# Output projection units rescheduled: a third fast operand pair, DMA-made weight halves and residual seeding for the first half, with earlier opening weight tiles

A Trainium2 kernel in Tile, reviewed for correctness before it was run.

## The reference

~~~python
import math
import jax, jax.numpy as jnp
from jax import lax
import numpy as np
D_MODEL = 2048
BATCH = 1
SEQ = 256
DEPTH = 2
MIX_WIDTH = D_MODEL
GLA_HEADS = 8
GLA_DV = (MIX_WIDTH // 2) // GLA_HEADS
GLA_DK = GLA_DV // 2
GLA_GATE_RANK = 16
GLA_GATE_TAU = 16.0
GLA_CHUNK = 64
SB_HEADS = 8
SB_DH = (MIX_WIDTH // 2) // SB_HEADS
SB_BLOCK = 128
D_FF = 4 * D_MODEL
EPS = 1e-6
COL_SIZES = (
    GLA_HEADS * GLA_DK,
    GLA_HEADS * GLA_DK,
    GLA_HEADS * GLA_DV,
    GLA_HEADS * GLA_DV,
    GLA_GATE_RANK,
    SB_HEADS * SB_DH,
    SB_HEADS * SB_DH,
    SB_HEADS * SB_DH,
)
D_IN = sum(COL_SIZES)
COL_SPLITS = tuple(int(v) for v in np.cumsum(COL_SIZES)[:-1])
kernel_name = "hybrid_gla_stickbreaking_parallel_heads"
def rms_norm(x, g):
    xf = x.astype(jnp.float32)
    y = xf * lax.rsqrt(jnp.mean(xf * xf, axis=-1, keepdims=True) + EPS)
    return (y * g.astype(jnp.float32)).astype(x.dtype)
def split_heads(t, n_heads):
    b, s, _ = t.shape
    return t.reshape(b, s, n_heads, -1).transpose(0, 2, 1, 3)
def gla_chunked(q, k, v, log_a):
    b_, h_, t_, dk = q.shape
    dv = v.shape[-1]
    n = t_ // GLA_CHUNK
    f32 = jnp.float32
    q = q.astype(f32).reshape(b_, h_, n, GLA_CHUNK, dk) * (dk ** -0.5)
    k = k.astype(f32).reshape(b_, h_, n, GLA_CHUNK, dk)
    v = v.astype(f32).reshape(b_, h_, n, GLA_CHUNK, dv)
    g = log_a.astype(f32).reshape(b_, h_, n, GLA_CHUNK, dk)
    bcum = jnp.cumsum(g, axis=3)
    b_last = bcum[:, :, :, -1:, :]
    q_e = q * jnp.exp(bcum)
    k_e = k * jnp.exp(-bcum)
    causal = jnp.tril(jnp.ones((GLA_CHUNK, GLA_CHUNK), dtype=bool))
    scores = jnp.einsum('bhncd,bhnsd->bhncs', q_e, k_e)
    scores = jnp.where(causal, scores, 0.0)
    o_intra = jnp.einsum('bhncs,bhnse->bhnce', scores, v)
    k_dec = k * jnp.exp(b_last - bcum)
    u = jnp.einsum('bhncd,bhnce->bhnde', k_dec, v)
    decay = jnp.exp(b_last[:, :, :, 0, :])
    def step(state, inp):
        d, uu = inp
        return d[..., None] * state + uu, state
    s0 = jnp.zeros((b_, h_, dk, dv), f32)
    _, s_prev = lax.scan(step, s0, (jnp.moveaxis(decay, 2, 0), jnp.moveaxis(u, 2, 0)))
    s_prev = jnp.moveaxis(s_prev, 0, 2)
    o_inter = jnp.einsum('bhncd,bhnde->bhnce', q_e, s_prev)
    return (o_intra + o_inter).reshape(b_, h_, t_, dv)
def stick_breaking_attention(q, k, v):
    b_, h_, t_, d = q.shape
    n_blocks = t_ // SB_BLOCK
    qf = q.astype(jnp.float32)
    kf = k.astype(jnp.float32)
    vf = v.astype(jnp.float32)
    scale = 1.0 / math.sqrt(d)
    key_pos = jnp.arange(t_)
    def one_block(i):
        start = i * SB_BLOCK
        qb = lax.dynamic_slice_in_dim(qf, start, SB_BLOCK, axis=2)
        z = jnp.einsum('bhqd,bhkd->bhqk', qb, kf) * scale
        q_pos = start + jnp.arange(SB_BLOCK)
        mask = key_pos[None, :] < q_pos[:, None]
        log_beta = jax.nn.log_sigmoid(z)
        log_1m = jnp.where(mask, jax.nn.log_sigmoid(-z), 0.0)
        suffix = lax.cumsum(log_1m, axis=3, reverse=True) - log_1m
        a = jnp.where(mask, jnp.exp(log_beta + suffix), 0.0)
        return jnp.einsum('bhqk,bhkd->bhqd', a, vf)
    out = lax.map(one_block, jnp.arange(n_blocks))
    return jnp.moveaxis(out, 0, 2).reshape(b_, h_, t_, d)
def hybrid_layer(x, attn_norm, w_in, w_gate_up, b_gate, gla_out_norm,
                 sb_q_norm, sb_k_norm, sb_out_norm, w_o, mlp_norm, w_up, w_down):
    b_, s_, _ = x.shape
    h = rms_norm(x, attn_norm)
    proj = jnp.einsum('bsd,de->bse', h, w_in)
    g_q, g_k, g_v, g_gate, g_lr, s_q, s_k, s_v = jnp.split(proj, COL_SPLITS, axis=-1)
    gate_logits = jnp.einsum('bsr,re->bse', g_lr, w_gate_up) + b_gate
    log_a = jax.nn.log_sigmoid(gate_logits.astype(jnp.float32)) / GLA_GATE_TAU
    o_gla = gla_chunked(split_heads(g_q, GLA_HEADS), split_heads(g_k, GLA_HEADS),
                        split_heads(g_v, GLA_HEADS), split_heads(log_a, GLA_HEADS))
    o_gla = rms_norm(o_gla.transpose(0, 2, 1, 3), gla_out_norm).astype(x.dtype)
    o_gla = o_gla * jax.nn.silu(g_gate.reshape(b_, s_, GLA_HEADS, GLA_DV))
    o_gla = o_gla.reshape(b_, s_, GLA_HEADS * GLA_DV)
    sq = rms_norm(split_heads(s_q, SB_HEADS), sb_q_norm)
    sk = rms_norm(split_heads(s_k, SB_HEADS), sb_k_norm)
    o_sb = stick_breaking_attention(sq, sk, split_heads(s_v, SB_HEADS))
    o_sb = rms_norm(o_sb.transpose(0, 2, 1, 3), sb_out_norm).astype(x.dtype)
    o_sb = o_sb.reshape(b_, s_, SB_HEADS * SB_DH)
    mixed = jnp.concatenate([o_gla, o_sb], axis=-1)
    x = x + jnp.einsum('bse,ed->bsd', mixed, w_o)
    hm = rms_norm(x, mlp_norm)
    up = jnp.square(jax.nn.relu(jnp.einsum('bsd,df->bsf', hm, w_up)))
    return x + jnp.einsum('bsf,fd->bsd', up, w_down)
def setup_inputs(seed: int = 0) -> dict:
    key = jax.random.key(seed)
    ks = jax.random.split(key, 16)
    f32 = jnp.float32
    nrm = lambda k, shape, s: jax.random.normal(k, shape, f32) * s
    gain = lambda k, shape: 1.0 + 0.02 * jax.random.normal(k, shape, f32)
    return {
        "x": jax.random.normal(ks[0], (BATCH, SEQ, D_MODEL), f32),
        "attn_norm": gain(ks[1], (DEPTH, D_MODEL)),
        "w_in": nrm(ks[2], (DEPTH, D_MODEL, D_IN), D_MODEL ** -0.5),
        "w_gate_up": nrm(ks[3], (DEPTH, GLA_GATE_RANK, GLA_HEADS * GLA_DK), GLA_GATE_RANK ** -0.5),
        "b_gate": nrm(ks[4], (DEPTH, GLA_HEADS * GLA_DK), 0.1),
        "gla_out_norm": gain(ks[5], (DEPTH, GLA_DV)),
        "sb_q_norm": gain(ks[6], (DEPTH, SB_DH)),
        "sb_k_norm": gain(ks[7], (DEPTH, SB_DH)),
        "sb_out_norm": gain(ks[8], (DEPTH, SB_DH)),
        "w_o": nrm(ks[9], (DEPTH, MIX_WIDTH, D_MODEL), MIX_WIDTH ** -0.5),
        "mlp_norm": gain(ks[10], (DEPTH, D_MODEL)),
        "w_up": nrm(ks[11], (DEPTH, D_MODEL, D_FF), D_MODEL ** -0.5),
        "w_down": nrm(ks[12], (DEPTH, D_FF, D_MODEL), D_FF ** -0.5),
    }
def reference(x, attn_norm, w_in, w_gate_up, b_gate, gla_out_norm, sb_q_norm,
              sb_k_norm, sb_out_norm, w_o, mlp_norm, w_up, w_down):
    for l in range(DEPTH):
        x = hybrid_layer(x, attn_norm[l], w_in[l], w_gate_up[l], b_gate[l], gla_out_norm[l],
                         sb_q_norm[l], sb_k_norm[l], sb_out_norm[l], w_o[l],
                         mlp_norm[l], w_up[l], w_down[l])
    return x
_drawn_inputs = setup_inputs
def setup_inputs(seed=0):
    import zlib
    import numpy as np
    out = dict(_drawn_inputs(seed))
    spreads = {}
    factors = {'b_gate': 2.973,
     'gla_out_norm': 6.064,
     'sb_q_norm': 7.746,
     'sb_k_norm': 8.0,
     'sb_out_norm': 3.82}
    for name, (base, spread) in spreads.items():
        noise = np.random.default_rng([zlib.crc32(name.encode()), seed]).standard_normal(out[name].shape)
        drawn = base * np.exp(spread * noise) if base else spread * noise
        out[name] = __import__('jax').numpy.asarray(drawn.astype(out[name].dtype))
    for name, factor in factors.items():
        out[name] = (out[name] * factor).astype(out[name].dtype)
    return out
~~~

## The kernel before

This version passed the check below.

Parts that the change does not touch are left out, as marked.

~~~python
import heapq
import math
from contextlib import ExitStack, nullcontext
import concourse.bass as bass
import concourse.tile as tile
from concourse import mybir
from concourse._compat import with_exitstack
from concourse.masks import make_identity
F32 = mybir.dt.float32
F32R = mybir.dt.float32r
BF16 = mybir.dt.bfloat16
AF = mybir.ActivationFunctionType
ALU = mybir.AluOpType
AX = mybir.AxisListType
P = 128
EPS = 1e-6
WARM0, WARM1 = 8, 13
T2 = 5
FAST = (1, 3, 5, 6)
EACH = [0, 0, 1, 1, 1, 1, 2, 3, 3, 3, 3, 2, 5, 5, 5, 5, 4, 6, 6, 6, 6, 4, 7, 7], FAST, (2, 4)
FEWER = [0, 0, 1, 1, 1, 1, 2, 3, 3, 3, 3, 2, 5, 5, 4, 6, 6, 6, 6, 4, 7, 7], (1, 3, 6), (2, 4)
FAST_OF = {"sxh": (0, 1, 3, 5, 6), "sx": FAST}
TWO_WAYS = (("sxh", 0),)
O0 = [4, 4, 5, 5, 6, 6, 7, 7, 0, 0, 0, 0, 1, 1, 1, 1, 2, 2, 3, 3], (0, 1), ()
O1 = [4, 4, 5, 5, 6, 6, 0, 0, 0, 0, 7, 7, 1, 1, 1, 1, 2, 2, 3, 3], (0, 1), ()
SEEDED = (("down", 0), ("down", 1), ("o", 1))
MORE = [0, 0, 0, 0, 2, 1, 1, 1, 1, 2, 3, 3, 3, 3, 4, 5, 5, 5, 5, 4, 6, 6, 6, 6, 7, 7], (0, 1, 3, 5, 6), (2, 4)
OWN = {("up", 0): MORE, ("up", 0, 0): EACH}
CAST, AHEAD_BY = 3, 1
RING, LOWS, ADDS, RAWS = 5, 4, 2, 3
BIG = ("up", "down", "iv", "ik", "iq")
DEPTH = 2
D = 2048
T = 256
NT = T // P
KT = D // P
DFF = 4 * D
H = 8
DK = 64
DV = 128
CHUNK = 64
RANK = 16
GATE_TAU = 16.0
NEG = -1e30
C_GQ, C_GK, C_GV, C_GG = 0, 512, 1024, 2048
C_LR = 3072
C_SQ, C_SK, C_SV = 3088, 4112, 5136
AHEAD = {"iv": C_SV, "ik": C_SK, "iq": C_GQ}
class Plan:
    GAP = 0.06
    class Piece:
        def __init__(self, engine, length, fn, deps, lag, take, sure, give):
            self.engine, self.length, self.fn, self.lag = engine, length, fn, lag
            self.take, self.sure, self.give = take, sure, give
            self.deps = deps
            self.users = []
            self.after = []
    def __init__(self):
        self.pieces = []
# ... lines 60 to 65 left out
    def run(self):
# ... lines 67 to 86 left out
        line = {e: [p for p in self.pieces if p.engine == e] for e in ("PE", "SP", "POOL")}
        free = dict.fromkeys(("PE", "SP", "POOL", "DVE", "ACT"), 0.0)
        left = {p: len(p.deps) for p in self.pieces}
        at = dict.fromkeys(self.pieces, 0.0)
# ... lines 91 to 98 left out
        while events:
# ... lines 100 to 102 left out
            if p is not None:
# ... lines 104 to 107 left out
                count += 1
            for e in free:
                if free[e] > now + 1e-9:
                    continue
                if e in ready:
# ... lines 113 to 127 left out
                order.append(p)
                free[e] = now + p.length
                heapq.heappush(events, (free[e], count, None, p.give))
                count += 1
                for u in p.users:
                    at[u] = max(
                        at[u], free[e] + p.lag + (0.0 if u.engine == e else self.GAP)
                    )
                    left[u] -= 1
# ... lines 137 to 140 left out
        for p in order:
            if p.fn:
                p.fn()
        return max(free.values())
@with_exitstack
def trunk_kernel(
# ... lines 147 to 162 left out
):
    nc = tc.nc
    PSUM = bass.MemoryType.PSUM
# ... lines 166 to 169 left out
    cpool = ctx.enter_context(tc.tile_pool(name="const", bufs=1, side="right"))
    xpool = ctx.enter_context(tc.tile_pool(name="resid", bufs=1, side="right"))
    apool = ctx.enter_context(tc.tile_pool(name="acts", bufs=17))
    ppool = ctx.enter_context(tc.tile_pool(name="parts", bufs=4))
    wpool = ctx.enter_context(tc.tile_pool(name="weights", bufs=3, side="right"))
    tpool = ctx.enter_context(tc.tile_pool(name="temps", bufs=2, side="right"))
    spool = ctx.enter_context(tc.tile_pool(name="stats", bufs=6, side="right"))
    pools = {}
    scopes = {}
    def open_scope(space, **want):
# ... lines 180 to 182 left out
        for key, bufs in want.items():
            pools[key] = es.enter_context(
                tc.tile_pool(
# ... lines 186 to 190 left out
    def act_tile(dt, shape=(P, 4, T)):
        return apool.tile(list(shape), dt, tag="act", name=nm("act"))
    def ps_tile():
        return pools["ps"].tile([P, 512], F32, tag="ps", name=nm("ps"))
    def acc_tile():
        return pools["acc"].tile([P, 2, 512], F32, tag="acc", name=nm("acc"))
    MLP = ("whi5", "dlo", "sxh", "sx", "ts", "raw2", "chi", "sxk", "sxhk")
    ATT = ("wg", "ident16", "mask16", "tri", "nones", "gmask", "reset", "v4", "lr", "lrT", "ha", "hh", "hl", "hA", "on", "dec", "S", "kdz", "row", "bc", "eg")
    MANUAL = {mybir.EngineType.PE, mybir.EngineType.DVE, mybir.EngineType.Activation}
    def tmp(tag, shape, dt=F32, bufs=2):
        pool = pools["att"] if tag in ATT else pools["mlp"] if tag in MLP else tpool
        return pool.tile(list(shape), dt, tag=tag, name=nm(tag), bufs=bufs)
    def att_psum():
        open_scope("psum", acc=2, ps=4)
    def new_bank(m):
        return pools["m"].tile([P, 512], F32, tag=f"m{m}", name=nm(f"m{m}_"))
    unused = {}
    def mlp_psum(first):
        order = (1, 6, 5, 7) if first else (5, 7, 1, 6)
        open_scope("psum", m=1)
        unused.update((m, new_bank(m)) for m in (*order, 2, 4, 3, 8))
# ... lines 212 to 214 left out
    def stat(n):
        return spool.tile([P, n], F32, tag=f"st{n}", name=nm("st"))
# ... lines 217 to 219 left out
    ident = cpool.tile([P, P], F32, name="ident")
# ... lines 221 to 263 left out
    NA = KT * DEPTH
    NB = NA + 4 * DEPTH
    graw = {}
    gcol = [cpool.tile([P, NA], F32, name="gcol_a"), cpool.tile([P, NB], F32, name="gcol_b")]
# ... lines 268 to 290 left out
    gqk = cpool.tile([P, DEPTH], F32, name="gqk")
# ... lines 292 to 303 left out
    xb = [xpool.tile([P, NT, 512], F32, name=f"xb{n}") for n in range(4)]
# ... lines 305 to 453 left out
    def new_ssq():
        return spool.tile([P, NT, 4], F32, tag="ssq", name=nm("ssq"), bufs=2)
# ... lines 456 to 468 left out
    def weight_parts(w2d, r0, c0, kt, width, fine=False, halves=1, order=lambda k: None):
        full = 2048 // kt
        raw = wpool.tile([P, kt, full], F32, tag="raw", name=nm("raw"))
# ... lines 472 to 475 left out
        for s in range(2):
            hk = kt // 2
            hi = ppool.tile([P, hk, full], F32R, tag="whi", name=nm("whi"), bufs=4)
            lo = ppool.tile([P, hk, full], F32R, tag="wlo", name=nm("wlo"), bufs=4)
# ... lines 480 to 605 left out
    def sb_scores(qT, kT, h):
# ... lines 607 to 622 left out
        W = 3 * T
# ... lines 624 to 635 left out
    def sb_weights(za, zb, sph, spl):
# ... lines 637 to 646 left out
        A = tmp("hA", [P, 3 * T], bufs=1)
# ... lines 648 to 688 left out
    def layer_units(l):
        units = []
        if l >= 0:
            units = [("g", 0, 0), ("o", 0, 0), ("o", 0, 1)]
            units += [(k, q, n2) for q in range(4) for k in ("up", "down") for n2 in range(2)]
        if l + 1 < DEPTH:
            units += [(kind, 0, 0) for kind in AHEAD]
        return units
    natural = {}
    def ordered(l, units, hT, rst, ug, gates_t, mixed=None, ons=None):
# ... lines 699 to 701 left out
        open_scope("sbuf", mlp=1)
        hm = Operand()
        ssq = new_ssq()
        ssq2 = new_ssq()
        plan = Plan()
        add = plan.add
        MM, TR, V2, V1, A2, A1 = 0.227, 0.108, 1.15, 0.61, 1.0, 0.55
        LAND = 7.0
        ADD = 6.0
# ... lines 711 to 714 left out
        def unit_order(u):
            kind, q, n2 = units[u]
            if kind == "g":
                return [i // 2 for i in range(8)], (), ()
            if kind == "o":
                return (O0, O1)[n2]
            if u and units[u - 1][0] == "down" and kind == "iv":
                return FEWER
            return OWN.get((kind, n2, q), OWN.get((kind, n2), EACH))
        def added(u, j):
            return j in unit_order(u)[2]
# ... lines 726 to 732 left out
        banks = {}
        free = {}
        whi, wlo, dlo, raws = [], [], [], []
        up, done = {}, {}
        x_done = {}
        before = [add("PE", 12 * MM, None) for _ in range(RING)]
        for p in before:
            whi.append([p])
        wlo.extend([p] for p in before[-LOWS:])
        gate_done = {}
        def copy_first(tt):
            nc.scalar.activation(
# ... lines 745 to 749 left out
        def squares(n, ss):
            return add(
                "ACT", 2 * A1, lambda: norm_squares(n, ss), x_done[n], take=1, sure=1, give=1
            )
        def norm_end(sq, ss):
# ... lines 755 to 763 left out
        if l < 0:
            rst, rst_done = norm_end(before[-1:], ssq_first)
            st["rst"] = rst
        for tt in range(NT):
            gate_done[0, tt] = add(
                "ACT", A1, lambda tt=tt: copy_first(tt), before[-2], gate_done.get((0, 0))
            )
        def made(f, got, tag_fast, first):
            box = []
            def part(k):
                if not box:
                    box.extend(f())
                box[k]()
            e = first
            if tag_fast:
                e = add("DVE", 1.25, lambda: part(0), first, take=1, sure=1 + got)
            b = add("ACT", A1 * (2 if tag_fast else 1), lambda: part(1), e)
            return add(
                "DVE", 1.1 if tag_fast else V1, lambda: part(2), b,
                give=tag_fast + got,
            )
        def turned(n, h2, m, op, key, ll, sums=False):
            turn, high, low, scaled = operand_parts(op, n, h2, key, ll, lambda: bank(m))
            i = 2 * n + h2
            a = add("PE", 4 * TR, turn, x_done[n], free[m])
            if sums and i in (FAST if op is hT else FAST_OF["sxh"]):
                box = []
                b = add("ACT", A1, lambda: box.append(scaled()), a, take=1)
                free[m] = [b]
                return made(
                    lambda: forms(op, i, box[0], None if op is hT else "sxh"), True, True, b
                )
            b = add("ACT", A1, high, a)
            c = add("DVE", 1.0, low, b)
            free[m] = [b, c]
            return c
        def weights(u, i):
            kind, q, n2 = units[u]
            if kind == "g":
                src = wl[4 * i * P : (4 * i + 4) * P, C_GG + 512 : C_GG + 1024]
            elif kind == "o":
                src = w_o[l][2 * i * P : (2 * i + 2) * P, n2 * 1024 : (n2 + 1) * 1024]
            elif kind == "up":
                c0 = q * 2048 + n2 * 1024
                src = w_up[l][2 * i * P : (2 * i + 2) * P, c0 : c0 + 1024]
            elif kind in AHEAD:
                c0 = AHEAD[kind]
                src = wn[2 * i * P : (2 * i + 2) * P, c0 : c0 + 1024]
            else:
                r0 = q * 2048 + 2 * i * P
                src = w_down[l][r0 : r0 + 2 * P, n2 * 1024 : (n2 + 1) * 1024]
            return src.rearrange("(k p) n -> p k n", p=P)
        def load(u, i):
            box = []
            x = len(raws)
            def fn():
                if x % RAWS >= 3:
                    box.append(tmp("raw2", [P, 2, 1024], bufs=RAWS - 3))
                else:
                    box.append(wpool.tile([P, 2, 1024], F32, tag="raw", name=nm("raw")))
# ... lines 824 to 829 left out
            if x >= RAWS:
                piece.after = raws[x - RAWS]
            raws.append(readers)
            return (lambda: box[0]), piece, readers
        def by_columns(u, i):
            order = unit_order(u)[0]
            return added(u, i) and i in (order[0], order[-1])
        def high_tile():
            if RING > 4 and len(whi) % RING == 0:
                return lambda: tmp("whi5", [P, 2, 512], F32R, bufs=1)
            return lambda: ppool.tile([P, 2, 512], F32R, tag="whi", name=nm("whi"), bufs=4)
        def rounded(u, j, s):
            box = {}
            sl = slice(s * 512, (s + 1) * 512)
            src = weights(u, j)[:, :, sl] if by_columns(u, j) else weights(u, j)[:, s : s + 1, :]
            def flat(key):
                t = box[key].rearrange("p c n -> p (c n)")
                return t.rearrange("p (k n) -> p k n", k=src.shape[1])
            def held_tile():
                box["h"] = tmp("chi", [P, 2, 512], F32R, bufs=CAST)
                nc.scalar.activation(box["h"][:, 0, :1], ident[:, :1], AF.Copy)
            def high():
                if "h" not in box:
                    box["h"] = tmp("chi", [P, 2, 512], F32R, bufs=CAST)
                nc.gpsimd.dma_start(flat("h"), src)
            def negated():
                box["l"] = tmp("dlo", [P, 2, 512], F32R, bufs=ADDS)
                nc.scalar.activation(box["l"], f32(box["h"]), AF.Copy, scale=-1.0)
            def add_weights():
                nc.gpsimd.dma_start(flat("l"), src, accum_op=ALU.add)
            users = [[], []]
            first = None
            if l < 0 and len(chi) < CAST:
                first = add("ACT", 0.2, held_tile, gate_done[0, 0])
            h = add(
                "POOL", 1.0, high, first, chi[-CAST] if len(chi) >= CAST else [],
                started[u - 1] if u else [], lag=LAND,
            )
            chi.append(users[0])
            if len(late) >= AHEAD_BY:
                late.pop(0)()
            got = [box, h, None, users]
            def rest():
                m = add("ACT", A2, negated, h, dlo[-ADDS] if len(dlo) >= ADDS else [])
                dlo.append(users[1])
                got[2] = add("POOL", 1.0, add_weights, m, lag=ADD)
            late.append(rest)
            return got
        def parts(src, readers, deps, n=2):
            box = {}
            new_high = high_tile()
            def high():
                box["h"] = new_high()
                nc.scalar.activation(box["h"][:, :n], src(), AF.Copy)
            def low():
                box["l"] = ppool.tile([P, 2, 512], F32R, tag="wlo", name=nm("wlo"), bufs=LOWS)
                nc.vector.tensor_tensor(
                    box["l"][:, :n], src(), f32(box["h"][:, :n]), ALU.subtract
                )
            h = add("ACT", A2 if n == 2 else A1, high, deps, whi[-RING], last.get("h"))
            whi.append([])
            lo = add("DVE", V2 if n == 2 else V1, low, h, wlo[-LOWS], last.get("l"))
            last["l"] = lo
            wlo.append([])
            whi[-1].append(lo)
            readers.append(lo)
            last["h"] = h
            readers.append(h)
            return box, h, lo, [whi[-1], wlo[-1]]
        last = {}
        sums13 = []
        chi, late, made_halves, started = [], [], {}, {}
        every = [
            (u, k, j, order[:k].count(j))
            for u in range(len(units))
            for order, _, by_dma in [unit_order(u)]
            for k, j in enumerate(order) if j in by_dma
        ]
        def halves(u, k):
            at = [e[:2] for e in every].index((u, k))
            for v, i, j, s in every[: at + AHEAD_BY + 1]:
                if (v, i) not in made_halves:
                    made_halves[v, i] = rounded(v, j, s)
            if at + AHEAD_BY >= len(every):
                while late:
                    late.pop(0)()
            return made_halves[u, k]
        def added_steps(u, j):
            kind, q, _ = units[u]
            op = {"up": hm, "down": up.get(q)}.get(kind, hT)
            def blk(k, tt):
                sl = slice(tt * P, (tt + 1) * P)
                return lambda: (op.t[j][:, k, 0, sl], op.t[j][:, k, 1, sl])
            for s in range(2):
                if by_columns(u, j):
                    prods = [
                        (m, [(blk(k, tt), k) for k in range(2)])
                        for tt, m in enumerate(((2, 4), (3, 8))[s])
                    ]
                else:
                    prods = [
                        (m, [(blk(s, tt), c)])
                        for c, ms in enumerate(((2, 4), (3, 8)))
                        for tt, m in enumerate(ms)
                    ]
                yield prods
        def steps(u, j, is_fast, r, ld, readers):
            kind, q, _ = units[u]
            op = {"g": hT_now, "o": mixed, "up": hm, "down": up.get(q)}.get(kind, hT)
            def blk(k, tt, j=j):
                sl = slice(tt * P, (tt + 1) * P)
                return lambda: (op.t[j][:, k, 0, sl], op.t[j][:, k, 1, sl])
            if kind == "g":
                for s in range(2):
                    yield parts(
                        lambda s=s: r()[:, s, :].rearrange("p (c n) -> p c n", c=2),
                        readers, ld,
                    ), [(m, [(blk(k, tt, 2 * j + s), k) for k in range(2)])
                        for tt, m in enumerate((1, 6))]
                return
            kept = kind in AHEAD or ({"up": "sxh", "down": "sx"}.get(kind), j) in TWO_WAYS
            def ext(i):
                return lambda: (op.x[j][:, i, 0, :], op.x[j][:, i, 1, :])
# ... lines 953 to 961 left out
            def w(k, c):
                return lambda: r()[:, k, c * 512 : (c + 1) * 512]
            def first():
                box["13"] = tmp("ts", [P, 2, 512], bufs=1)
                ends = r().rearrange("p k (c n) -> p (k c) n", c=2)[:, ::3, :]
                combine(box["13"], ends, w(0, 1)().unsqueeze(1).to_broadcast([P, 2, 512]))
            box = {}
            t13 = add("DVE", V2, first, ld, sums13[-1] if sums13 else [])
            t2 = vector(w(0, 1), lambda: box["13"][:, 0, :], w(1, 1), t13)
            sums13.append([])
# ... lines 972 to 1001 left out
        def down_tail(u):
            n2 = units[u][2]
            x11, x21, x12, x22 = (
                (lambda ap=xb[2 * n2 + c][:, tt, :]: ap) for c in range(2) for tt in range(2)
            )
            box = {}
# ... lines 1008 to 1010 left out
                box["w"] = tmp("t2", [P, 512], bufs=T2)
                nc.scalar.activation(box["w"], banks[1], AF.Copy)
            def sums(p):
                c = add("ACT", A1, copy, p[1], take=1, sure=1)
                s = [
                    vector(x12, bk(5), x12, p[5]), vector(x22, bk(5), x22, p[5]),
                    vector(x11, bk(1), x11, p[1]),
                ]
                w = vector(dw, bk(6), dw, c, p[6], op=ALU.subtract)
                a = vector(x12, dw, x12, w, s[0])
                v = vector(dw, bk(7), dw, a, p[7])
                b = vector(x21, x21, dw, v, op=ALU.subtract)
                d = vector(x22, dw, x22, v, b, s[1])
                d.give = 1
                free.update({5: s[:2], 1: [c, s[2]], 6: [w], 7: [v]})
                box["s"] = (s[2], b, a, d)
            def half(c, p):
                got = []
                for tt, (m, dst) in enumerate((((2, x11), (4, x21)), ((3, x12), (8, x22)))[c]):
                    free[m] = [vector(dst, bk(m), dst, p[m])]
                    got += [*free[m], box["s"][2 * c + tt]]
                x_done[2 * n2 + c] = got
            return sums, half
        def seed(m, x):
            banks[m] = bank(m)
            nc.scalar.activation(banks[m], x(), AF.Copy)
        def seeded_tail(u):
            kind, q, n2 = units[u]
            end = kind == "down" and q == 3 and l + 1 == DEPTH
            x11, x21, x12, x22 = (
                (lambda ap=xb[2 * n2 + c][:, tt, :]: ap) for c in range(2) for tt in range(2)
            )
            seeds = {
                m: add("ACT", A1, lambda m=m, x=x: seed(m, x), free[m], x_done.get(2 * n2 + c))
                for m, x, c in ((2, x11, 0), (4, x21, 0), (3, x12, 1), (8, x22, 1))
            }
            box = {}
            def dw():
                return box["w"]
            def new_dw():
                box["w"] = tmp("t2", [P, 512], bufs=T2)
                combine(box["w"], banks[6], x11(), ALU.subtract)
            def sums(p):
                c = add(
                    "ACT", A1, lambda: nc.scalar.activation(x11(), banks[1], AF.Copy),
                    p[1], seeds[2],
                )
                w = add("DVE", V1, new_dw, c, p[6], take=1, sure=1)
                a = vector(x12, bk(5), dw, w, p[5], seeds[3])
                b = vector(dw, bk(7), dw, a, p[7])
                d = vector(x22, bk(5), dw, b, p[5], seeds[8])
                free.update({1: [c], 6: [w], 5: [a, d], 7: [b]})
                box["s"] = (c, b, a, d)
            def half(c, p):
                got = []
                for tt, (m, dst) in enumerate((((2, x11), (4, x21)), ((3, x12), (8, x22)))[c]):
                    def fn(m=m, dst=dst, tt=tt):
                        if m == 4:
                            combine(dst(), banks[m], dw(), ALU.subtract)
                        else:
                            combine(dst(), banks[m], dst())
                        if end:
                            n = 2 * n2 + c
                            nc.sync.dma_start(ov[:, tt, n * 512 : (n + 1) * 512], xb[n][:, tt, :])
                    before = [box["s"][2 * c + tt], seeds[m]] + [box["s"][3]] * (m == 4)
                    free[m] = [add("DVE", V1, fn, p[m], before, give=m == 4)]
                    got += free[m]
                x_done[2 * n2 + c] = got
            return seeds, sums, half
        def up_tail(u):
# ... lines 1081 to 1090 left out
            def sums(p):
                c = add("ACT", A1, copy, p[1])
                w = add("DVE", V1, new_dw, c, p[6], take=1, sure=1)
                a = vector(y(1, 0), bk(5), lambda: box["w"], w, p[5])
                b = vector(y(0, 1), bk(7), lambda: box["w"], w, a, p[7])
                b.give = 1
                d = vector(y(1, 1), bk(5), y(0, 1), b, p[5])
                free.update({1: [c], 6: [w], 5: [a, d], 7: [b]})
                box["s"] = (c, b, a, d)
            into = kind not in AHEAD
            if not into:
                natural[kind] = box
            def half(h, p):
                box["r", h] = []
                for tt, m in enumerate(((2, 4), (3, 8))[h]):
                    minus = ALU.subtract if (h, tt) == (0, 1) else ALU.add
                    before = [box["s"][2 * h + tt]] + [box["s"][3]] * ((h, tt) == (0, 1))
                    a = vector(y(h, tt), bk(m), y(h, tt), p[m], before, op=minus)
                    free[m] = [a]
                    def relu(tt=tt):
                        nc.scalar.activation(
# ... lines 1112 to 1114 left out
                        )
                    box["r", h].append(add("ACT", A1, relu, a, rr_done if into else rst_done))
            def turn(h):
                _, q, n2 = units[u]
                op = up.setdefault(q, Operand())
                for i, m in enumerate(((5, 7), (1, 6))[h]):
                    def turn_one(i=i, m=m):
# ... lines 1122 to 1129 left out
                    def square(i=i):
# ... lines 1131 to 1134 left out
                        )
                    a = add("PE", 4 * TR, turn_one, box["r", h], free[m])
                    sq = add("ACT", A1, square, a, box.get("sq"), take=1, sure=4 * n2 + 2 * h + i not in FAST_OF["sx"])
                    box["sq"] = sq
                    free[m] = [sq]
                    pair = 4 * n2 + 2 * h + i
                    done["down", q, pair] = made(
                        lambda i=i, pair=pair: forms(op, pair, box["t", h, i], "sx"),
                        True, pair in FAST_OF["sx"], sq,
                    )
            return sums, half, turn
        def gate(g):
            y = gates_t[g]
            ends = []
            for tt in range(NT):
# ... lines 1150 to 1156 left out
                def least(gx=gx, box=box):
                    nc.vector.scalar_tensor_tensor(
                        box[0], gx(), 0.0, box[0], ALU.min, ALU.subtract
                    )
                a = add("ACT", 3 * A1, logs, gate_done[g, tt], before[-1], take=1, sure=1)
                b = add("DVE", V1, least, a)
                c = add(
                    "ACT", A1,
                    lambda box=box: nc.scalar.activation(box[0], box[0], AF.Exp), b,
                )
# ... lines 1167 to 1170 left out
            for hp in range(2):
# ... lines 1172 to 1175 left out
                        c = hp * 2 * P
                        nc.vector.tensor_tensor(
                            o4[:, :, tt, :], o4[:, :, tt, :],
                            gates_t[g][:, tt, c : c + 2 * P].rearrange("p (h d) -> p h d", d=P),
                            ALU.mult,
                        )
                m = (5, 7)[hp]
                box = []
                def turn(e=e, m=m, box=box):
                    pt = bank(m)
                    for b in range(4):
                        nc.tensor.transpose(
                            pt[:, b * P : (b + 1) * P], ons[e][:, b * P : (b + 1) * P], ident
                        )
                    box.append(pt.rearrange("p (h t) -> p h t", t=T))
                gcol = gain("gla", l)
                def high(e=e, box=box):
                    nc.scalar.activation(
                        mixed.pair(e)[:, :, 0, :], box[0], AF.Copy, scale=gcol
                    )
                def low(e=e, box=box):
                    d = mixed.t[e]
                    nc.vector.scalar_tensor_tensor(
                        d[:, :, 1, :], box[0], gcol, f32(d[:, :, 0, :]), ALU.mult, ALU.subtract
                    )
                def scaled(box=box):
                    box.append(tmp("t2", [P, 2, T], bufs=T2))
                    nc.scalar.activation(box[1], box[0], AF.Copy, scale=gcol)
                a = add("DVE", 0.7, gated, ends)
                turns.append((g, 4 * TR, turn, a, m, e, high, low, scaled, box))
        def turn_gated():
            g, cost, turn, a, m, e, high, low, scaled, box = turns.pop(0)
            p = add("PE", cost, turn, a, free[m])
            if e in O0[1]:
                b = add("ACT", A1, scaled, p, take=1)
                free[m] = [b]
                done["o", 0, e] = made(lambda: forms(mixed, e, box[1], "sx"), True, True, b)
            else:
                b = add("ACT", A1, high, p)
                done["o", 0, e] = add("DVE", 0.7, low, b)
                free[m] = [b, done["o", 0, e]]
        def g_tail(p):
            gates_t.append(None)
            def copy(tt, m):
                if tt == 0:
                    gates_t[1] = act_tile(F32, (P, NT, 512))
                nc.scalar.activation(
                    gates_t[1][:, tt, :], banks[m], AF.Copy, scale=rst[:, tt : tt + 1]
                )
            for tt, m in enumerate((1, 6)):
                free[m] = [gate_done.get((1, 0))]
                gate_done[1, tt] = add("ACT", A1, lambda a=(tt, m): copy(*a), p[m], free[m])
                free[m] = [gate_done[1, tt]]
            gate(1)
        for m in (5, 7, 1, 6, 2, 4, 3, 8):
            free[m] = []
        hT_now = hT
        turns, tails = [], {}
        opened = [gate_done[0, 1]] if l < 0 else []
        if l < 0:
            for i in FAST:
                done[units[0][0], 0, i] = made(
                    lambda i=i: forms(hT, i, turned0[i], None), False, True, before[-2]
                )
        else:
            hT = Operand()
            gate(0)
        for u, (kind, q, n2) in enumerate(units):
            order, quick, by_dma = unit_order(u)
            seeds = {}
            if (kind, n2) in SEEDED:
                seeds, *tails[u] = seeded_tail(u)
            elif kind != "g":
# ... lines 1249 to 1257 left out
            for k, j in enumerate(order):
# ... lines 1259 to 1265 left out
                else:
                    (box, h, lo, users), prods = next(running[j])
                ready = done.get((kind, q, j))
                for m, blocks in prods:
                    begin, end = m not in begun, last_use[m] == k
                    begun.add(m)
                    p[m] = add(
                        "PE", 3 * MM * len(blocks),
                        lambda a=(m, blocks, box, begin, end, seeds): product(*a),
                        h, lo, ready, free[m] if begin else [], opened if u == 0 else [],
                        seeds.get(m) if begin else [],
                    )
                    started.setdefault(u, p[m])
                    for tile_users in users:
                        tile_users.append(p[m])
                if kind == "g" and k == 4 or kind == "o" and n2 == 0 and k == 5:
                    turn_gated()
                    turn_gated()
                if k < 2 and was and was[0] == "up":
                    tails[u - 1][2](k)
                if k < 2 and was and was[0] == "o":
                    n = 2 * was[2] + k
                    for h2 in range(2):
                        done["up", 0, 2 * n + h2] = turned(
                            n, h2, ((5, 7), (1, 6))[k][h2], hm, "mlp", l, sums=True
                        )
                if 0 <= l < DEPTH - 1 and k < 2 and (units[u] == ("down", 3, 1) or kind == "iv"):
                    n = k + 2 * (kind == "iv")
                    for h2 in range(2):
                        done["iv", 0, 2 * n + h2] = turned(
                            n, h2, ((5, 7), (1, 6))[k][h2], hT, "attn", l + 1, sums=True
                        )
                if kind != "g" and k == max(last_use[m] for m in (5, 7, 1, 6)):
# ... lines 1299 to 1302 left out
            if kind == "g":
                g_tail(p)
            if kind == "o" and n2 == 1:
                rr, rr_done = norm_end([squares(n, ssq) for n in range(4)], ssq)
            if units[u] == ("down", 3, 1) and l + 1 < DEPTH:
                st["rst"], rst_done = norm_end([squares(n, ssq2) for n in range(4)], ssq2)
        with tc.manual_schedule(engines=MANUAL):
            plan.run()
        return hT
    hT = Operand()
    ssq_first = new_ssq()
    st = {}
# ... lines 1315 to 1317 left out
    wait_on_x(WARM0)
    st["first"] = norm_operand(hT, 0, "attn", 0, lambda: turn_gains(0))
    wait_on_x(WARM1)
    hooks = {}
    def next_x(n):
        load_x(n)
        with tc.issue_after(st["mm"]):
            norm_operand(hT, n, "attn", 0)
    for n, at in ((1, (0, 0)), (2, (0, 1)), (3, (1, 1))):
        hooks[at] = lambda n=n: next_x(n)
    for n in range(4):
        after((3, 5, 6, 7)[n], lambda n=n: norm_squares(n, ssq_first))
    def opening(i, k):
# ... lines 1331 to 1333 left out
        return his[4 * i + (3 if i else max(1, k))]
    u0 = unit(hT, w_in[0], 0, C_GV, 512, hooks=hooks, fine=1, order=opening)
    natural["gv"] = act_tile(F32, (P, NT, 512))
    assert not held
    ordered(-1, layer_units(-1), hT, None, u0, [natural["gv"]])
    for l in range(DEPTH):
        wl = w_in[l]
        mixed = Operand()
        rst = st["rst"]
        open_scope("sbuf", att=1)
# ... lines 1344 to 1346 left out
        if l == 0:
            load_small()
            after(5, finish_small)
            after(6, lambda: values(natural["gv"], natural["gv"]))
        def sb_heads(g, v, first):
            state = {}
            def scores(hp):
# ... lines 1354 to 1358 left out
            def outs(hp):
# ... lines 1360 to 1362 left out
                o = norm_pair(po)
                after(3, lambda: to_operand(mixed, 4 + 2 * g + hp, o, gain("so", l)))
            for hp in range(2):
                after(first[hp], lambda hp=hp: scores(hp))
        qT, kT = {}, {}
        def keys(g, wait):
            kT[g] = act_tile(F32)
            sb_qk(None, 0, 4, 0, rst, None, kT[g], wait, natural["ik"][g])
        after(2, lambda: keys(0, 5))
        ua = unit(hT, wl, 0, C_LR, RANK + 2 * P)
        lr = tmp("lr", [P, NT, RANK], bufs=1)
        for tt in range(NT):
# ... lines 1375 to 1455 left out
        after(1, gate_rows)
        ub = unit(hT, wl, 0, C_SQ + 2 * P, 2 * P)
        sb_qk(ub, 0, 2, 2, rst, gqk[:, l : l + 1], qT[0], 3)
        for b in range(2):
# ... lines 1460 to 1464 left out
        after(2, lambda: keys(1, 3))
        uq = unit(hT, wl, 0, C_SQ + 512, 512)
        qT[1] = act_tile(F32)
        sb_qk(uq, 0, 4, 0, rst, gqk[:, l : l + 1], qT[1], 3)
# ... lines 1469 to 1483 left out
        def gla_pair(e, v, vc):
            pu = ps_tile()
            S = tmp("S", [P, 3, P], bufs=3)
# ... lines 1487 to 1544 left out
        for g in range(2):
# ... lines 1546 to 1548 left out
            else:
                v = values(unit(hT, wl, 0, C_GV + g * 512, 512), value_tile())
                start = 1
            for hp in range(2):
                after(start + 3 * hp, lambda e=2 * g + hp, v=v, c=hp * 2 * P: gla_pair(e, v, c))
        ug = unit(hT, wl, 0, C_GG, 512)
        gates_t = [act_tile(F32, (P, NT, 512))]
        assert not held
        hT = ordered(l, layer_units(l), hT, rst, ug, gates_t, mixed, ons)
_INS = [
    "x", "attn_norm", "w_in", "w_gate_up", "b_gate", "gla_out_norm", "sb_q_norm",
    "sb_k_norm", "sb_out_norm", "w_o", "mlp_norm", "w_up", "w_down",
]
_OUTS = [((1, 256, 2048), "float32")]
def build(shapes):
# ... lines 1564 to 1568 left out
    for name in _INS:
        shape, dtype = shapes[name]
        args.append(
            nc.dram_tensor(
# ... lines 1573 to 1575 left out
    for i, (shape, dtype) in enumerate(_OUTS):
        dt = _mybir.dt.from_np(_np.dtype(dtype))
        args.append(nc.dram_tensor(f"out_{i}_dram", shape, dt, kind="ExternalOutput").ap())
# ... lines 1579 to 1589 left out
~~~

## The change

The change brings the two output-projection units in line with the MLP units. A third operand pair goes through the seven-product form, and two SB pairs per unit take their rounded weight halves from GpSimd DMAs. The first output unit also starts its four result banks from the residual in PSUM, which removes vector additions from its tail. In the opening pass the first cast tiles are claimed earlier, so that their weight loads start sooner.

~~~diff
--- before.py
+++ after.py
@@ -20,11 +20,11 @@
 EACH = [0, 0, 1, 1, 1, 1, 2, 3, 3, 3, 3, 2, 5, 5, 5, 5, 4, 6, 6, 6, 6, 4, 7, 7], FAST, (2, 4)
 FEWER = [0, 0, 1, 1, 1, 1, 2, 3, 3, 3, 3, 2, 5, 5, 4, 6, 6, 6, 6, 4, 7, 7], (1, 3, 6), (2, 4)
 FAST_OF = {"sxh": (0, 1, 3, 5, 6), "sx": FAST}
 TWO_WAYS = (("sxh", 0),)
-O0 = [4, 4, 5, 5, 6, 6, 7, 7, 0, 0, 0, 0, 1, 1, 1, 1, 2, 2, 3, 3], (0, 1), ()
-O1 = [4, 4, 5, 5, 6, 6, 0, 0, 0, 0, 7, 7, 1, 1, 1, 1, 2, 2, 3, 3], (0, 1), ()
-SEEDED = (("down", 0), ("down", 1), ("o", 1))
+O0 = [4, 4, 5, 6, 6, 5, 7, 0, 0, 0, 0, 7, 1, 1, 1, 1, 2, 2, 2, 2, 3, 3], (0, 1, 2), (5, 7)
+O1 = [4, 4, 5, 0, 0, 0, 0, 5, 6, 1, 1, 1, 1, 6, 2, 2, 2, 2, 7, 7, 3, 3], (0, 1, 2), (5, 6)
+SEEDED = (("down", 0), ("down", 1), ("o", 0), ("o", 1))
 MORE = [0, 0, 0, 0, 2, 1, 1, 1, 1, 2, 3, 3, 3, 3, 4, 5, 5, 5, 5, 4, 6, 6, 6, 6, 7, 7], (0, 1, 3, 5, 6), (2, 4)
 OWN = {("up", 0): MORE, ("up", 0, 0): EACH}
 CAST, AHEAD_BY = 3, 1
 RING, LOWS, ADDS, RAWS = 5, 4, 2, 3
@@ -859,9 +859,9 @@
                 nc.gpsimd.dma_start(flat("l"), src, accum_op=ALU.add)
             users = [[], []]
             first = None
             if l < 0 and len(chi) < CAST:
-                first = add("ACT", 0.2, held_tile, gate_done[0, 0])
+                first = add("ACT", 0.2, held_tile, before[0])
             h = add(
                 "POOL", 1.0, high, first, chi[-CAST] if len(chi) >= CAST else [],
                 started[u - 1] if u else [], lag=LAND,
             )
@@ -915,9 +915,9 @@
                     late.pop(0)()
             return made_halves[u, k]
         def added_steps(u, j):
             kind, q, _ = units[u]
-            op = {"up": hm, "down": up.get(q)}.get(kind, hT)
+            op = {"o": mixed, "up": hm, "down": up.get(q)}.get(kind, hT)
             def blk(k, tt):
                 sl = slice(tt * P, (tt + 1) * P)
                 return lambda: (op.t[j][:, k, 0, sl], op.t[j][:, k, 1, sl])
             for s in range(2):
@@ -1040,9 +1040,9 @@
             x11, x21, x12, x22 = (
                 (lambda ap=xb[2 * n2 + c][:, tt, :]: ap) for c in range(2) for tt in range(2)
             )
             seeds = {
-                m: add("ACT", A1, lambda m=m, x=x: seed(m, x), free[m], x_done.get(2 * n2 + c))
+                m: add("ACT", A1, lambda m=m, x=x: seed(m, x), free[m], gate_done[0, 1], x_done.get(2 * n2 + c))
                 for m, x, c in ((2, x11, 0), (4, x21, 0), (3, x12, 1), (8, x22, 1))
             }
             box = {}
             def dw():
@@ -1205,9 +1205,9 @@
                 turns.append((g, 4 * TR, turn, a, m, e, high, low, scaled, box))
         def turn_gated():
             g, cost, turn, a, m, e, high, low, scaled, box = turns.pop(0)
             p = add("PE", cost, turn, a, free[m])
-            if e in O0[1]:
+            if e in O0[1] + O1[1]:
                 b = add("ACT", A1, scaled, p, take=1)
                 free[m] = [b]
                 done["o", 0, e] = made(lambda: forms(mixed, e, box[1], "sx"), True, True, b)
             else:
~~~

## The check

The check is the build for the chip, then a run in the instruction-level simulator with its race detector on. The run must end, and the outputs must be finite and agree with the reference within bounds. The ways it can end:

A. it passes
B. a data race: two accesses to the same memory (SBUF, PSUM or DRAM) that nothing orders, a PSUM bank conflict among them
C. a semaphore race: a wait that different increments can meet, or an increment or clear that is not ordered with a wait and can change what the wait sees
D. deadlock or hang: instructions wait on each other for ever, whether the build finds the cycle, the simulator stops, or the run times out
E. NaN or inf turns up in an output or on the way
F. wrong values: finite, but they differ from the reference by more than the check allows
G. a read of memory that was never written or still holds another tile's data, or an access out of bounds
H. the build refuses the kernel: no space, an operand or instruction that the hardware rules do not allow, or a check of the builder such as low-precision accumulation
I. the chip stops the program with an error

## The review, before the run

**Orders.** `O0` and `O1` hold pairs 0, 1 and 2 four times and every other pair twice, which matches `(0, 1, 2)` fast. Pairs 5 and 7 (or 5 and 6) are added and are never `order[0]` or `order[-1]`. `by_columns` is therefore false, and `src` is `[P, 1, 1024]`, which `flat` handles. Safe.

**Operand of the added steps.** `{"o": mixed, ...}` is needed, since the default would be `hT`. Pairs 5 to 7 come from `to_operand(mixed, 4 + 2 * g + hp, ...)`. Safe.

**Fast pair 2.** `if e in O0[1] + O1[1]` sends e=2 to `forms`. Its turn is added after k == 5 of the first output unit, and pair 2 is first read at k = 16, so `done["o", 0, 2]` exists. Three `sx` tiles are used here, where the down units use four. Safe.

**DMA rings.** The first `halves` call comes in unit 1, where `started[0]` exists. The look-ahead into unit 2 needs `started[1]`, set at k = 0. `chi[-CAST]` names the half three back, whose products are already added. `dlo[-ADDS]` holds likewise. Safe.

**Opening tiles.** `held_tile` now follows `before[0]`. It only claims a slot and writes one column, and the DMA overwrites it under Tile's ordering. This changes timing only.

**Tail of the first output unit.** `c` overwrites x11 after `seeds[2]`, `a` overwrites x12 after `seeds[3]`, and `d` overwrites x22 after `seeds[8]`. x21 is rewritten only in `half`. The same function already serves `("o", 1)`. Safe.

**Order of the seeds.** `gate_done[0, 1]` puts the ACT copies after both `copy_first` calls. ACT therefore cannot wait at a seed for a bank that a later `copy_first` frees. Deadlock looks closed.

**Least trusted place: `("o", 0)` in `SEEDED`.** `seed` writes the bank with `nc.scalar.activation(banks[m], x(), AF.Copy)`, and the matmuls must then add to it without a start flag. The Trainium skill's "PSUM — Partial Sum Buffer" page says ScalarE writes leave the written bits alone. It also says a matmul without the start flag overwrites wherever the bit is clear. Here the whole seed survives only if, on each quadrant, the last start-flagged matmul there in that physical bank, and what followed it, set all 512 columns.

For `("o", 1)` and both down units this holds. The previous unit wrote banks 2, 4, 3 and 8 in full, and transposes go only to 5, 7, 1 and 6.

For `("o", 0)` nothing in this PSUM scope has written 2, 4, 3 or 8. The `g` unit uses `(1, 6)`, and `turn_gated` uses `(5, 7)`. The bits are whatever attention left.

`mlp_psum` creates `(*order, 2, 4, 3, 8)`, while attention opened `acc=2, ps=4`, two 2-bank tiles followed by four single banks. `order` swaps (1, 6) and (5, 7) as pairs, which fits the two `acc` slots. That places 2, 4, 3 and 8 on the four `ps` banks.

Their last writers are probably `gla_pair` tiles such as `pu`. Those bodies are hidden, but 128-column head or chunk regions are likely. Each region that starts its own group clears the whole bank's bits on its quadrants, so perhaps only the last 128 of 512 columns stay set. Three states of 128 would cover only 384 columns in any case.

The first product would then replace the seed. Parts of residual columns 0 to 1023 would lose x, of size about 1, in both layers. The numbers would stay finite and no race would be reported. No line shown sets the bits first.

The doubt that remains is the bank layout. If 2, 4, 3 and 8 lie on `acc`, the last 512-wide units leave every bit set and the seed holds. `opened` in the first pass hints a little that way.

**Numerics.** One more seven-product pair with high and low parts adds little error.

A 0.33, B 0.02, C 0.01, D 0.05, E 0.02, F 0.50, G 0.03, H 0.03, I 0.01

Forecast: F

## The result

The version gave wrong values.

~~~text
output 0 (1, 256, 2048): relative error 3.389e-01 (under 2e-2 is asked for); farthest at (0, 133, 883): 2.5212087631225586 for 21.701343536376953
~~~

## The repair

A later version passed the same check. Against the failing version:

~~~diff
--- before.py
+++ after.py
@@ -17,19 +17,19 @@
 WARM0, WARM1 = 8, 13
 T2 = 5
 FAST = (1, 3, 5, 6)
 EACH = [0, 0, 1, 1, 1, 1, 2, 3, 3, 3, 3, 2, 5, 5, 5, 5, 4, 6, 6, 6, 6, 4, 7, 7], FAST, (2, 4)
 FEWER = [0, 0, 1, 1, 1, 1, 2, 3, 3, 3, 3, 2, 5, 5, 4, 6, 6, 6, 6, 4, 7, 7], (1, 3, 6), (2, 4)
 FAST_OF = {"sxh": (0, 1, 3, 5, 6), "sx": FAST}
 TWO_WAYS = (("sxh", 0),)
 O0 = [4, 4, 5, 6, 6, 5, 7, 0, 0, 0, 0, 7, 1, 1, 1, 1, 2, 2, 2, 2, 3, 3], (0, 1, 2), (5, 7)
 O1 = [4, 4, 5, 0, 0, 0, 0, 5, 6, 1, 1, 1, 1, 6, 2, 2, 2, 2, 7, 7, 3, 3], (0, 1, 2), (5, 6)
-SEEDED = (("down", 0), ("down", 1), ("o", 0), ("o", 1))
+SEEDED = (("down", 0), ("down", 1), ("o", 1))
 MORE = [0, 0, 0, 0, 2, 1, 1, 1, 1, 2, 3, 3, 3, 3, 4, 5, 5, 5, 5, 4, 6, 6, 6, 6, 7, 7], (0, 1, 3, 5, 6), (2, 4)
 OWN = {("up", 0): MORE, ("up", 0, 0): EACH}
 CAST, AHEAD_BY = 3, 1
 RING, LOWS, ADDS, RAWS = 5, 4, 2, 3
 BIG = ("up", "down", "iv", "ik", "iq")
 DEPTH = 2
 D = 2048
 T = 256
 NT = T // P
~~~

## Why

**Fault.** The change put `("o", 0)` into `SEEDED`. That unit's tail became `seeded_tail`, where ScalarE writes the residual into four result banks with `nc.scalar.activation(banks[m], x(), AF.Copy)`. The products then have to add onto it.

The Trainium skill's "PSUM — Partial Sum Buffer" page says such a write neither sets nor clears the written bits. A matmul without the start flag adds where the bit is set and overwrites where it is clear. The seed therefore survives only where the bit is already set.

**Why this unit alone.** The other seeded units follow a unit that wrote banks 2, 4, 3 and 8 with 512-column products, so every bit is set. The first output unit follows only the gate unit, whose results go to `(1, 6)`, and turns in `(5, 7)`. In the new PSUM scope no matmul has written 2, 4, 3 or 8. Their bits are what the attention phase left in the physical banks.

**The lost residual.** Where a bit was clear, the first product replaced the seed. `sums` overwrites x11, x12 and x22 after the seeds, and `half` rewrites x21. Nothing adds the residual again, so that part of x disappears. The result is finite and every access is ordered.

**The message.** Row 133, column 883 is `xb[1]`, tt = 1, offset 371. That is x22 of n2 = 0, seeded in bank 8 by `(8, x22, 1)`.

The gap is 21.70 − 2.52 = 19.18. The reference's scales put the mixed features near rms 3.7, so x entering the second layer has rms about sqrt(1 + 13.8 + 1.5) ≈ 4.0. A gap of 19 fits one extreme element of that residual, and is too large for one directly lost element of the first layer's unit-size x. What a loss in the first layer does through the second layer's attention is not worked out here.

If the relative error is a ratio of norms, losing all of columns 0 to 1023 in the second layer would give about 4.0 · sqrt(0.5) / 5.6 ≈ 0.5. The reported 0.339 is smaller, which suggests that part of the seeds survived. These are estimates.

**Repair.** Its one line takes `("o", 0)` out of `SEEDED`. The unit goes back to the unseeded tail, where VectorE adds the results onto x in SBUF, as in `vector(x12, bk(5), x12, p[5])`. With `seeds` empty, the first product in each bank can carry the start flag, and it leaves the bits set for the seeded `("o", 1)`. This is a cure, paid for with the vector additions the change meant to save.

The rest of the change stands in the passing version and has no part in the fault: `O0` and `O1`, `"o": mixed`, `before[0]`, `O0[1] + O1[1]` and the `gate_done[0, 1]` dependency.

**Not settled.** The bodies of `product` and `bank` and most attention groups are left out. Which columns of which banks had clear bits, which attention matmul cleared them, and the exact bank placement are inferred. Keeping the seed but first setting the bits with a full-width start-flagged matmul should also work; not run.

## On a chip

It should be expected to do harm on a chip too: the Trainium skill's "PSUM — Partial Sum Buffer" page says that ScalarE writes leave the bits alone, that bits persist from earlier matmuls, and that a mistake gives wrong numbers with no error. How much of the residual is lost would depend on the bits that attention leaves, which the code shown does not fix.

## The review in hindsight

The forecast was right, and the repair supports its reason. The step that decided it was "For `("o", 0)` nothing in this PSUM scope has written 2, 4, 3 or 8." It asked of each seeded unit which matmul last wrote its banks, instead of accepting "The same function already serves `("o", 1)`. Safe." as covering the seed.

One real flaw is the size given to the damage. The review said the residual lost was "x, of size about 1, in both layers". In the second layer x already holds the first layer's output. The reference's gains, such as `'gla_out_norm': 6.064` and `'sb_out_norm': 3.82`, raise its rms to about 4, and the reported gap of 19 fits that.

The account of which columns stay set rested on bodies that are left out, and the review marked it as probable. Offset 371 lies outside the last 128 columns, so the failure does not contradict it.

## What to carry to other kernels

When ScalarE or VectorE seeds a PSUM bank and matmuls accumulate onto it without a start flag, find the last matmuls in that physical bank and check that they left the bits set on every column and quadrant the seed needs. Seeding that works in a later unit proves nothing for the first unit of a scope, where the bits come from whoever used the banks before. A non-zero seed depends on those bits; where they cannot be shown to be set, add the residual after evacuation or bring it in through a start-flagged matmul.
